# A change to a kernel

A Trainium2 kernel in raw Bass. Each change is traced through the code before it is run; then its result is given, and at the end why.

## The inputs

From the reference program:

~~~python
D_MODEL = 1024
BATCH = 1
SEQ = 1024
DEPTH = 2
DEC_BATCH = 8
DEC_SEQ = 8
PAST_LEN = 2048
PAGE_SIZE = 128
CONV_DIM = D_MODEL // 4
CONV_GROUPS = 4
CONV_W = 3
HG_WIDTH = D_MODEL // 4
HG_HEADS = 4
HG_DK = HG_WIDTH // HG_HEADS
HG_DV = HG_WIDTH // HG_HEADS
HG_CHUNK = 64
ATT_WIDTH = D_MODEL // 2
HEAD_DIM = 64
N_HEADS = ATT_WIDTH // HEAD_DIM
N_KV = 4
KV_WIDTH = N_KV * HEAD_DIM
IDX_HEADS = 8
IDX_DIM = 32
TOPK_MAX = 256
Q_BLOCK = 128
MIX_WIDTH = CONV_DIM + HG_WIDTH + ATT_WIDTH
N_MEM = 256
X_HEADS = 4
X_HEAD_DIM = 128
X_WIDTH = X_HEADS * X_HEAD_DIM
D_FF = 4 * D_MODEL
ROPE_THETA = 10000.0
LN_EPS = 1e-5
DN_ALPHA = (2 * DEPTH) ** 0.25
DN_BETA = (8 * DEPTH) ** -0.25
SPLIT_SIZES = (CONV_DIM, CONV_DIM, CONV_DIM, HG_WIDTH, HG_WIDTH, HG_WIDTH, HG_WIDTH,
               ATT_WIDTH, KV_WIDTH, KV_WIDTH, IDX_HEADS * IDX_DIM, IDX_DIM, IDX_HEADS)
SPLIT_POINTS = tuple(int(s) for s in np.cumsum(SPLIT_SIZES)[:-1])
N_IN = sum(SPLIT_SIZES)
F32 = jnp.float32
~~~

The reference program's inputs, by name, type and shape:

~~~text
x_prompt: float32 [1, 1024, 1024]
x_sample: float32 [8, 8, 1024]
cache_k: float32 [2, 160, 128, 4, 64]
cache_v: float32 [2, 160, 128, 4, 64]
cache_kidx: float32 [2, 160, 128, 32]
state_hgrn: float32 [2, 8, 4, 64, 64]
state_conv: float32 [2, 8, 2, 256]
cache_mem_k: float32 [2, 8, 256, 4, 128]
cache_mem_v: float32 [2, 8, 256, 4, 128]
page_table: int32 [8, 16]
mem_prompt: float32 [1, 256, 1024]
w_in: float32 [2, 1024, 3112]
w_conv: float32 [2, 3, 256]
hg_lb_logits: float32 [2, 256]
hg_norm: float32 [2, 256]
w_out: float32 [2, 1024, 1024]
ln1_g: float32 [2, 1024]
ln1_b: float32 [2, 1024]
w_xq: float32 [2, 1024, 512]
w_xk: float32 [2, 1024, 512]
w_xv: float32 [2, 1024, 512]
w_xo: float32 [2, 512, 1024]
ln2_g: float32 [2, 1024]
ln2_b: float32 [2, 1024]
w_up: float32 [2, 1024, 4096]
w_down: float32 [2, 4096, 1024]
ln3_g: float32 [2, 1024]
ln3_b: float32 [2, 1024]
~~~

## The kernel

This version passes the check below. Parts that the changes do not touch are left out, as marked.

~~~python
from contextlib import ExitStack, contextmanager
import concourse.bass as bass
from concourse import mybir
F32 = mybir.dt.float32
F32R = mybir.dt.float32r
BF16 = mybir.dt.bfloat16
U8 = mybir.dt.uint8
I32 = mybir.dt.int32
ALU = mybir.AluOpType
ACT = mybir.ActivationFunctionType
AX = mybir.AxisListType.X
P = 128
D = 1024
DEPTH = 2
SEQ = 1024
DB, DT = 8, 8
NS = DB * DT
TOK = SEQ + NS
NT = SEQ // P + 1
KC = D // P
# ... lines 21 to 25 left out
IH, ID = 8, 32
NMEM, XH, XD = 256, 4, 128
# ... lines 28 to 35 left out
ALPHA = (2 * DEPTH) ** 0.25
# ... lines 37 to 58 left out
RR = OFF["S"]
class Chain:
    def __init__(self, eng, sem):
        self.eng, self.sem, self.n = eng, sem, 0
# ... lines 63 to 70 left out
def rows(t):
    return P if t < NT - 1 else NS
def build(nc, i, o):
    ctx = ExitStack()
    with ctx:
# ... lines 76 to 80 left out
        par = ctx.enter_context(nc.sbuf_tensor("par", [P, NPAR], F32))
# ... lines 82 to 85 left out
        ps = ctx.enter_context(nc.psum_tensor("ps", [P, 8 * 512], F32))
# ... lines 87 to 90 left out
        def sem(name):
            s = stacks[-1].enter_context(nc.semaphore(name))
            sems.append(s)
            return s
# ... lines 95 to 114 left out
        def bank(n, w=512):
            return ps[:, n * 512:n * 512 + w]
        def tcol(t):
            return slice(t * P, t * P + rows(t))
        ident = cs("ident")
# ... lines 120 to 131 left out
        with nc.Block() as block:
# ... lines 133 to 149 left out
            def _(dve):
# ... lines 151 to 161 left out
                dve.tensor_tensor(stat[:, 8:10], l1, stat[:, 4:6], ALU.subtract).then_inc(s_lb, 1)
# ... lines 163 to 201 left out
        env = dict(nc=nc, i=i, o=o, at=at, cs=cs, bank=bank, tcol=tcol, ps=ps, sem=sem, ident=ident, ident16=ident16,
# ... lines 203 to 221 left out
        with nc.Block() as block:
            @block.sync
            def _(sp):
                X = at("X", 0, NT, D)
                sp.dma_start(o["y_prompt"][0].rearrange("(t p) d -> p t d", p=P), X[:, 0:NT - 1, :]).then_inc(s_yo, 16)
                sp.dma_start(o["y_sample"].rearrange("b t d -> (b t) d"), X[0:NS, NT - 1, :]).then_inc(s_yo, 16)
# ... lines 228 to 237 left out
def topk(e, dve, ch):
    S, M = e["at"]("S", 0, SOFF + SW), e["at"]("M", 0, 2304 + SW)
# ... lines 240 to 309 left out
def index_block(e):
    nc, i, o, at, bank, tcol, sem, layer = (e[k] for k in ("nc", "i", "o", "at", "bank", "tcol", "sem", "layer"))
    ident, w_idx, ps = e["ident"], e["w_idx"], e["ps"]
    X = at("X", 0, NT, D)
# ... lines 314 to 327 left out
    S = at("S", 0, SOFF + SW)
# ... lines 329 to 349 left out
    with nc.Block() as block:
        @block.sync
        def _(sp):
# ... lines 353 to 355 left out
            sp.dma_start(o["y_prompt"][0].rearrange("(t p) d -> p t d", p=P), X[:, 0:NT - 1, :]).then_inc(s_xo, 16)
            sp.dma_start(o["y_sample"].rearrange("b t d -> (b t) d"), X[0:NS, NT - 1, :]).then_inc(s_xo, 16)
# ... lines 358 to 369 left out
        def _(pe):
# ... lines 371 to 381 left out
            def turn(j):
                R = rows(TILES[j])
                pe.wait_ge(s_ro, j + 1)
                if j:
                    pe.wait_ge(s_qk, j)
                for n, src in enumerate((rr[0:R, j % 2, 0:128], rr[0:R, j % 2, 128:256], kr[0:R, j % 2, :])):
                    ins = pe.transpose(bank(5)[:, n * P:n * P + R], src, ident[0:R, 0:R])
                ins.then_inc(s_qp, 1)
# ... lines 390 to 464 left out
        def _(act):
# ... lines 466 to 497 left out
            def summed(m):
# ... lines 499 to 501 left out
                act.copy(S[half, SOFF + 512 * (a % 2):SOFF + 512 * (a % 2) + 512], bank(6)[half, :]).then_inc(s_ss, 1)
            for j, t in enumerate(TILES):
# ... lines 504 to 508 left out
                act.copy(zi[0:R, j % 2, 0:288], bank(4, 296)[0:R, 0:288]).then_inc(s_zi, 1)
                if j:
                    qk(j - 1)
                if j == 1:
                    act.wait_ge(s_wt, 1)
                    act.copy(WS.rearrange("p a s -> p (a s)"), bank(6, 4 * NS)).then_inc(s_ws, 1)
# ... lines 515 to 534 left out
        def _(dve):
# ... lines 536 to 546 left out
            def add(n):
# ... lines 548 to 552 left out
                if t < NT - 1:
                    acc, parts = S[:, off + a:off + b], [(4 * g + h, r[:, n % 2, h * w:(h + 1) * w]) for h in range(4)]
                else:
                    acc = acc_own[0:NS]
                    parts = [(h, r[0:NS, n % 2, h % 4 * w + h // 4 * NS:h % 4 * w + h // 4 * NS + NS]) for h in range(IH)]
# ... lines 558 to 618 left out
SEG = [(0, 384), (384, 768), (768, TOK)]
# ... lines 620 to 625 left out
def mixer_block(e):
    nc, i, o, at, bank, tcol, sem, layer = (e[k] for k in ("nc", "i", "o", "at", "bank", "tcol", "sem", "layer"))
    ident, par, ps = e["ident"], e["par"], e["ps"]
# ... lines 629 to 649 left out
    s_hin, s_oa = sem("hg_state_in"), sem("hg_sample_att_o")
# ... lines 651 to 655 left out
    s_hz, s_ap, s_ad, s_kp, s_ke, s_pp, s_sv, s_op, s_oe = (sem(n) for n in (
# ... lines 657 to 667 left out
    YT = at("A", 0, KC, TOK)
# ... lines 669 to 711 left out
    with nc.Block() as block:
# ... lines 713 to 758 left out
        def _(pe):
# ... lines 760 to 775 left out
            def turn(n, t, chunks):
                R = rows(t)
                pe.wait_ge(s_rot, n + 1)
                if n >= 2:
                    pe.wait_ge(s_re, n - 1)
                for c in range(chunks):
                    ins = pe.transpose(bank(n % 2)[:, c * P:c * P + R], rk[0:R, n % 2, c * P:(c + 1) * P],
                                       ident[0:R, 0:R])
                ins.then_inc(s_rp, 1)
# ... lines 785 to 833 left out
            def tile_out(t):
# ... lines 835 to 846 left out
                for c in range(2):
# ... lines 848 to 855 left out
                    if c:
                        pe.wait_ge(s_oa, 2)
                    for hh in range(2):
                        ins = values(c, hh)
                    ins.then_inc(s_oa, 1)
                    pe.wait_ge(s_oa, 2 * c + 1)
# ... lines 862 to 867 left out
                    if c == 0:
                        ins.then_inc(s_oa, 1)
                ins.then_inc(s_op, 1)
# ... lines 871 to 922 left out
        def _(act):
# ... lines 924 to 926 left out
            def feat():
# ... lines 928 to 932 left out
                p0, x = (f % 2) * 1536, dst[f // 2][:, f % 2, :]
                act.copy(x[:, 0:768].rearrange("p (n s) -> p n s", n=2),
                         ps[:, p0:p0 + 1024].rearrange("p (n s) -> p n s", n=2)[:, :, 0:384])
                act.copy(x[:, 768:TOK], ps[:, p0 + 1024:p0 + 1024 + TOK - 768]).then_inc(s_fe, 1)
            def turned(n, t, chunks):
                act.wait_ge(s_rp, n + 1)
                src = bank(n % 2, chunks * P).rearrange("p (c s) -> p c s", c=chunks)[:, :, 0:rows(t)]
                if chunks == 2:
                    act.copy(kT[:, :, tcol(t)], src).then_inc(s_re, 1)
                else:
                    act.mul(qT[:, :, tcol(t)], src, -(HD ** -0.5)).then_inc(s_re, 1)
            for _ in range(8):
                feat()
            for n in range(2):
                for t in range(NT):
# ... lines 948 to 951 left out
                    if n == 0:
                        act.copy(V[0:R, t, :], bank(6 + u % 2)[0:R, 256:512])
                        act.copy(zk[0:R, u % 2, 0:256], bank(6 + u % 2)[0:R, 0:256]).then_inc(s_ue, 1)
                    else:
                        act.copy(zk[0:R, u % 2, :], bank(6 + u % 2)[0:R, :]).then_inc(s_ue, 1)
# ... lines 957 to 964 left out
            for t in range(NT):
                u, R = 2 * NT + t, rows(t)
                act.wait_ge(s_up, u + 1)
                act.copy(GI[0:R, t, :], bank(6 + u % 2, 256)[0:R, :]).then_inc(s_ue, 1)
# ... lines 969 to 986 left out
            def k_turned(t):
# ... lines 988 to 991 left out
                act.copy(KHT[0:R, t % 2, :], bank(4, 256)[0:R, :]).then_inc(s_ke, 1)
            def o_copied(t):
                R = rows(t)
                act.wait_ge(s_op, t + 1)
# ... lines 996 to 1140 left out
        def _(dve):
# ... lines 1142 to 1175 left out
            def keep_att(t, n):
# ... lines 1177 to 1179 left out
                if n == 0:
# ... lines 1181 to 1184 left out
                    if 6 <= t < NT - 1:
                        dve.wait_ge(s_op, t - 5)
# ... lines 1187 to 1191 left out
            def state(t):
                if t < NT - 1:
# ... lines 1194 to 1196 left out
                    if t >= 1:
                        dve.wait_ge(s_op, t)
# ... lines 1199 to 1207 left out
                dve.wait_ge(s_op, NT)
# ... lines 1209 to 1219 left out
            def unit(t):
# ... lines 1221 to 1259 left out
def attend_block(e):
    nc, i, o, at, bank, tcol, sem, layer = (e[k] for k in ("nc", "i", "o", "at", "bank", "tcol", "sem", "layer"))
    ident, ident16 = e["ident"], e["ident16"]
    qT, kT, V = at("X", 0, 4, TOK), at("X", 4 * TOK, 2, TOK), at("X", 6 * TOK, NT, 256)
    YT = at("A", 0, KC, TOK)
# ... lines 1265 to 1275 left out
    for n, (t, c) in enumerate(units):
        W = (t + 1) * P
# ... lines 1278 to 1287 left out
    parts = [(0, 3), (3, 5), (5, 6), (6, 7), (7, 8)]
# ... lines 1289 to 1308 left out
    with nc.Block() as block:
        @block.sync
        def _(sp):
# ... lines 1312 to 1321 left out
            WO, s_wo = at("W", 0, KC, D), e["s_wo"]
# ... lines 1323 to 1340 left out
        def _(pe):
# ... lines 1342 to 1351 left out
            def turn(q):
                n, tiles = groups[q]
                pe.wait_ge(s_sc, 2 * n + 2)
                if q >= 2:
                    pe.wait_ge(s_ga, q - 1)
                for k, (j, hh) in enumerate(tiles):
                    ins = pe.transpose(bank(4 + q % 2)[:, k * P:(k + 1) * P], Pb[:, buf(n), hh, j * P:(j + 1) * P], ident)
                ins.then_inc(s_tg, 1)
            def values(q):
# ... lines 1361 to 1367 left out
                for k, (j, hh) in enumerate(tiles):
# ... lines 1369 to 1373 left out
            def prompt(p):
# ... lines 1375 to 1378 left out
                for n in range(n0, n1):
                    ahead = of_unit[n + 2] if n + 2 < n1 else []
                    for k, q in enumerate(groups_of[n]):
                        for ci in ahead[k:k + 1]:
                            scores(ci)
                        turn(q)
# ... lines 1385 to 1422 left out
            def sample_turn(bp, g):
# ... lines 1424 to 1428 left out
                for k in range(4 if g < 4 else 1):
                    j = 4 * g + k
                    w = P if j < NPG else NS
                    ins = pe.transpose(bank(4 + m % 2)[0:w, k * P:(k + 1) * P], PS[:, j * P:j * P + w], ident)
# ... lines 1433 to 1447 left out
            def sample_out(bp):
                pe.wait_ge(s_zv, bp + 1)
                pe.transpose(bank(zbank[bp])[:, P:2 * P], YR[:, bp % 2, :], ident).then_inc(s_zw, 1)
            for bp in range(DB // 2):
# ... lines 1452 to 1462 left out
                for g in range(5):
# ... lines 1464 to 1467 left out
                    if g == 1:
                        pe.wait_ge(s_ye, parts[bp][1])
# ... lines 1470 to 1481 left out
        def _(act):
            def exp(n, hh):
                t, c = units[n]
                W = (t + 1) * P
# ... lines 1486 to 1490 left out
            def copy_turned(q):
# ... lines 1492 to 1495 left out
                act.copy(PT[:, q % 4, 0:len(tiles) * P], bank(4 + q % 2, len(tiles) * P)).then_inc(s_ga, 1)
            def copy_out(t):
                act.wait_ge(s_pv, groups_of[4 * t + 3][-1] + 1)
                act.copy(YT[:, 4:8, tcol(t)], bank(6 + t % 2).rearrange("p (c s) -> p c s", c=4)).then_inc(s_ye, 1)
            def prompt(p):
# ... lines 1501 to 1515 left out
                copy_out(parts[p][1] - 1)
            for bp in range(DB // 2):
# ... lines 1518 to 1520 left out
                for g in range(0, 5, 2):
# ... lines 1522 to 1525 left out
                    act.copy(PTS[0:w, 4 * g:4 * g + cnt, :].rearrange("p a b -> p (a b)"),
# ... lines 1527 to 1532 left out
        def _(dve):
# ... lines 1534 to 1558 left out
            def scale(n, hh):
                W = (units[n][0] + 1) * P
# ... lines 1561 to 1590 left out
            def sample_out(bp):
                for k in range(2):
                    part = slice(64 * k, 64 * k + 64)
                    for b2 in range(2):
# ... lines 1595 to 1597 left out
                        ins = dve.tensor_copy(YT[part, 4:8, s0:s0 + DT].rearrange("p (r g) s -> p r g s", r=2),
# ... lines 1599 to 1631 left out
class Norm:
    def __init__(self, e, name, X, lnt):
        self.e, self.X, self.g, self.b = e, X, lnt[:, 0:D], lnt[:, D:2 * D]
        sem = e["sem"]
        self.in_, self.var, self.root, self.unit, self.ready, self.shift = (
# ... lines 1637 to 1640 left out
    def load(self, sp, n, layer):
        sp.dma_start(self.g, lay(self.e["i"]["ln"], layer)[:, n, :].broadcast_to([P, D])).then_inc(self.in_, 16)
        sp.dma_start(self.b, lay(self.e["i"]["ln"], layer)[:, n + 1, :].broadcast_to([P, D])).then_inc(self.in_, 16)
    def stats(self, ch, dve, t):
        R, k = rows(t), t % 2
        for a in range(2):
            ins = dve.bn_stats(self.st[0:R, k, 6 * a:6 * a + 6], self.X[0:R, t, 512 * a:512 * a + 512])
            ch.mark(ins)
        ch.wait()
        mv = self.mv[0:R, 4 * k:4 * k + 4]
        ch(dve.bn_aggr(mv[:, 0:2], self.st[0:R, k, :]))
        dve.tensor_scalar(mv[:, 2:3], mv[:, 1:2], EPS, None, ALU.add).then_inc(self.var, 1)
    def act(self, act, ch, t):
        R, k = rows(t), t % 2
# ... lines 1655 to 1658 left out
    def unit_shift(self, ch, dve, t):
        R, k = rows(t), t % 2
# ... lines 1661 to 1663 left out
        if t >= 2:
            dve.wait_ge(self.unit, t - 1)
# ... lines 1666 to 1669 left out
    def unit_act(self, act, t):
        R, k = rows(t), t % 2
        x = self.X[0:R, t, :]
        act.wait_ge(self.shift, t + 1)
        act.activation(x, x, ACT.Identity, bias=self.rt[0:R, 4 * k + 2:4 * k + 3],
                       scale=self.rt[0:R, 4 * k + 3:4 * k + 4]).then_inc(self.unit, 1)
    def unit_rows(self, ch, dve, t):
        R, k = rows(t), t % 2
        v, r = self.mv[0:R, 4 * k + 2:4 * k + 3], self.rt[0:R, 4 * k + 1:4 * k + 2]
        a, b = self.rt[0:R, 4 * k + 2:4 * k + 3], self.rt[0:R, 4 * k + 3:4 * k + 4]
        dve.wait_ge(self.root, t + 1)
        ch(dve.tensor_scalar(a, r, v, r, ALU.mult, ALU.mult))
        ch(dve.tensor_scalar(a, a, -0.5, 1.5, ALU.mult, ALU.add))
        ch(dve.tensor_scalar(b, r, a, None, ALU.mult))
        x = self.X[0:R, t, :]
        dve.tensor_scalar(x, x, self.mv[0:R, 4 * k:4 * k + 1], b, ALU.subtract, ALU.mult).then_inc(self.unit, 1)
    def pool(self, ch, pool, t):
        R = rows(t)
        x = self.X[0:R, t, :]
        if t == 0:
            pool.wait_ge(self.in_, 32)
# ... lines 1691 to 1696 stand in the diff
    ident, ps = e["ident"], e["ps"]
    X, YT = at("X", 0, NT, D), at("A", 0, KC, TOK)
    WO = at("W", 0, KC, D)
    MT, MKT, WKV = at("W", 0, KC, NMEM), at("W", 0, XH, NMEM), at("W", 2048, KC, 512)
    ln = Norm(e, "ln1", X, at("W", 6144, 2 * D))
    MV, MK = at("W", 8192, 2, 512), at("W", 9216, 2, 512)
# ... lines 1703 to 1708 stand in the diff
    s_mp, s_me, s_mt, s_mte, s_mo = (sem(n) for n in ("mem_done", "mem_copied", "mem_turned", "mem_turn_copied", "mem_out"))
    s_op, s_oa, s_ht, s_he = (sem(n) for n in ("out_done", "out_added", "h_turned", "h_copied"))
    s_wq = e["s_wq"] = sem("w_xq")
    with nc.Block() as block:
        @block.sync
        def _(sp):
            w = lambda n: lay(i[n], layer).rearrange("l (k p) n -> p (l k) n", p=P)
            sp.dma_start(X[:, 0:NT - 1, :], o["y_prompt"][0].rearrange("(t p) d -> p t d", p=P)).then_inc(s_xi[0], 16)
            sp.dma_start(X[0:NS, NT - 1, :], o["y_sample"].rearrange("b t d -> (b t) d")).then_inc(s_xi[1], 16)
            sp.wait_ge(s_wlo, KC)
            ln.load(sp, 0, layer)
            sp.dma_start(MT, i["memT"].rearrange("(k p) m -> p k m", p=P)).then_inc(s_m[0], 16)
            sp.dma_start(WKV, w("w_xk")).then_inc(s_m[1], 16)
            sp.wait_ge(s_mp, 2)
            sp.dma_start(WKV, w("w_xv")).then_inc(s_m[2], 16)
            sp.wait_ge(s_mp, 4)
            sp.dma_start(WKV, w("w_xq")).then_inc(s_wq, 16)
            sp.wait_ge(s_me, 4)
            sp.dma_start(lay(o["mem_k"], layer).rearrange("l b (m p) d -> p (l b m) d", p=P), MK).then_inc(s_mo, 16)
            sp.dma_start(lay(o["mem_v"], layer).rearrange("l b (m p) d -> p (l b m) d", p=P), MV).then_inc(s_mo, 16)
            sp.wait_ge(s_mo, 32)
        @block.tensor
        def _(pe):
            def memory(n):
                if n % 2 == 0:
                    pe.wait_ge(s_m[1 + n // 2], 16)
                if n >= 2:
                    pe.wait_ge(s_me, n - 1)
                for k in range(KC):
                    ins = pe.matmul(bank(6 + n % 2), MT[:, k, (n % 2) * P:(n % 2 + 1) * P], WKV[:, k, :],
                                    start=(k == 0), stop=(k == KC - 1))
# ... lines 1740 to 1746 stand in the diff
                    for c in range(4):
                        k = 4 * half + c
                        ins = pe.transpose(bank(4 + half)[:, c * P:c * P + R], X[0:R, t, k * P:(k + 1) * P],
                                           ident[0:R, 0:R])
                    ins.then_inc(s_ht, 1)
            def product(t, k):
                R = rows(t)
                yh, yl = YH[t % 2][:, k, 0:R], YL[t % 2][:, k, 0:R]
                for p, (y, w) in enumerate(((yh, WH), (yh, WL), (yl, WH))):
                    for a in range(2):
                        ins = pe.matmul(bank(2 * (t % 2) + a)[0:R, :], y, w[:, k, 512 * a:512 * a + 512],
# ... lines 1758 to 1772 stand in the diff
                if t == 4:
                    pe.wait_ge(s_m[0], 16)
# ... lines 1775 to 1786 stand in the diff
            act.preload_act_table_set("natural_log_exp_and_others")
            def memory(n):
                act.wait_ge(s_mp, n + 1)
                act.copy((MK, MV)[n // 2][:, n % 2, :], bank(6 + n % 2)).then_inc(s_me, 1)
            def hcopy(t):
                for half in range(2):
                    act.wait_ge(s_ht, 2 * t + half + 1)
# ... lines 1794 to 1810 stand in the diff
                    mix_high(t + 2)
                ln.act(act, ch, t)
                if t >= 2:
                    hcopy(t - 2)
# ... lines 1815 to 1831 stand in the diff
        def _(dve):
# ... lines 1833 to 1862 stand in the diff
    ident, ps = e["ident"], e["ps"]
    X, HT = at("X", 0, NT, D), at("A", 0, KC, TOK)
    WQ = at("W", 2048, KC, 512)
    MV, MKT = at("W", 8192, 2, 512), at("W", 0, XH, NMEM)
    QX = at(RR, 0, XH, TOK)
    r0 = XH * TOK
    WO = at(RR, r0 + 11776, 4, D)
    QM = at(RR, r0, DB, XH, NS)
    SK = [at(*x, XH, NMEM) for x in ((RR, r0 + 2048), (RR, r0 + 3072), ("W", 9216), ("W", 1024))]
    SV = [at(*x, 2, 512) for x in ((RR, r0 + 4096), (RR, r0 + 5120), ("W", 6144), ("W", 7168))]
    Pb, PT = at(RR, r0 + 6144, 2, XH * NMEM), at(RR, r0 + 8192, 2 * XH, P)
    OT = at(RR, r0 + 9216, XH, P)
    ln = Norm(e, "ln2", X, at(RR, r0 + 9728, 2 * D))
    NM, RS, RI = e["stat"][:, 0:8], e["stat"][:, 8:16], e["stat"][:, 16:24]
    s_wq, s_wo = e["s_wq"], sem("w_xo")
    s_sk, s_sv = [sem(f"mem_keys{n}") for n in range(4)], [sem(f"mem_values{n}") for n in range(4)]
    s_qp, s_qe, s_qm = (sem(n) for n in ("xq_done", "xq_copied", "xq_masked"))
# ... lines 1880 to 1882 left out
    s_gv, s_ge, s_gt, s_gc, s_l8 = (sem(n) for n in (
        "xo_rows_done", "xo_rows_copied", "xo_rows_turned", "xo_picked_dve", "ln2_sample_rows"))
    SV += [x.rearrange("p h m -> p (h m)").rearrange("p (a n) -> p a n", a=2) for x in SK]
    PB8 = at(RR, r0 + 8192, 2, DB, XH * DT)
    OG = Pb[:, 1, :].rearrange("p (g n) -> p g n", g=2)
    def pick(h):
        src = ps[:, 1024:2048].rearrange("p (g h j r q) -> p g h j r q", g=2, h=XH, j=4, r=XH)[:, :, h, :, h, :]
        return OT[:, h, 0:NS].rearrange("p (g j q) -> p g j q", g=2, j=4), src
    with nc.Block() as block:
        @block.sync
        def _(sp):
            sp.dma_start(WO, lay(i["w_xo"], layer).rearrange("l (k p) n -> p (l k) n", p=P)).then_inc(s_wo, 16)
            ln.load(sp, 2, layer)
# ... lines 1896 to 1898 left out
            def values_in(b):
                sp.dma_start(SV[b], lay(i["mem_v"], layer)[:, b].rearrange("l (a p) d -> p (l a) d", p=P)
                             ).then_inc(s_sv[b % 4], 16)
            for b in range(4):
                keys_in(b)
                values_in(b)
            for b in range(4, DB):
                sp.wait_ge(s_sb, b - 3)
                keys_in(b)
            sp.wait_ge(s_sb, DB)
            for b in range(4, DB):
# ... lines 1910 to 1923 stand in the diff
                R = rows(t)
                if t:
                    pe.wait_ge(s_ex, t)
                if t < NT - 1:
                    for h in range(XH):
                        ins = pe.matmul(ps[:, h * NMEM:(h + 1) * NMEM], QX[:, h, tcol(t)], MKT[:, h, :],
                                        start=True, stop=True)
                else:
                    pe.wait_ge(s_qm, 1)
                    for b in range(DB):
                        pe.wait_ge(s_sk[b % 4], 16 * (b // 4 + 1))
                        for h in range(XH):
                            ins = pe.matmul(ps[0:R, h * NMEM:(h + 1) * NMEM], QM[:, b, h, :], SK[b % 4][:, h, :],
# ... lines 1937 to 1940 left out
            def turn(t):
                R = rows(t)
                if t < NT - 1:
                    pe.wait_ge(ln.ready, t + 1)
                else:
                    pe.wait_ge(s_l8, 1)
                for half in range(2):
                    if 2 * t + half >= 1:
                        pe.wait_ge(s_he, 2 * t + half)
                    for c in range(4):
                        k = 4 * half + c
                        ins = pe.transpose(bank(7)[:, c * P:c * P + R], X[0:R, t, k * P:(k + 1) * P], ident[0:R, 0:R])
                    ins.then_inc(s_ht, 1)
            def turn_p(t):
# ... lines 1955 to 1958 left out
                for n in range(8):
                    ins = pe.transpose(bank(2 + n // 4)[:, (n % 4) * P:(n % 4) * P + R],
                                       Pb[0:R, t % 2, n * P:(n + 1) * P], ident[0:R, 0:R])
                ins.then_inc(s_tp, 1)
            def values(t):
# ... lines 1964 to 1966 left out
                if t < NT - 1:
                    for h in range(XH):
# ... lines 1969 to 1972 left out
                else:
# ... lines 1974 to 1984 left out
                    for g in range(2):
                        pe.wait_ge(s_ge, g + 1)
                        for h in range(XH):
                            ins = pe.transpose(bank(2 + g)[:, h * P:(h + 1) * P], OG[:, g, h * P:(h + 1) * P], ident)
                    ins.then_inc(s_gt, 1)
            def project(t):
# ... lines 1991 to 2000 left out
                for k in range(XH):
                    for a in range(2):
                        ins = pe.matmul(bank(5 + a)[0:R, :], OT[:, k, 0:R], WO[:, k, 512 * a:512 * a + 512],
                                        start=(k == 0), stop=(k == XH - 1))
                ins.then_inc(s_xp, 1)
            scores(0)
            for t in range(NT + 3):
                if t + 1 < NT:
                    scores(t + 1)
                if t < NT:
                    turn_p(t)
                if 1 <= t <= NT:
                    project(t - 1)
                if t < NT:
                    values(t)
                if t >= 3:
                    turn(t - 3)
        @block.scalar
        def _(act):
            ch = chains(e, act, "act")
# ... lines 2021 to 2030 stand in the diff
                if t >= 2:
                    act.wait_ge(s_tp, t - 1)
                for h in range(XH):
                    ins = act.activation(Pb[0:R, k, h * NMEM:(h + 1) * NMEM], ps[0:R, h * NMEM:(h + 1) * NMEM],
                                         ACT.Exp, bias=NM[0:R, 4 * k + h:4 * k + h + 1],
                                         accum_out=RS[0:R, 4 * k + h:4 * k + h + 1])
                ins.then_inc(s_ex, 1)
            def hcopy(t):
                for half in range(2):
                    act.wait_ge(s_ht, 2 * t + half + 1)
                    act.copy(HT[:, 4 * half:4 * half + 4, tcol(t)],
                             bank(7).rearrange("p (c s) -> p c s", c=4)[:, :, 0:rows(t)]).then_inc(s_he, 1)
            exp(0)
            for t in range(NT + 3):
                if t < NT:
# ... lines 2046 to 2051 left out
                    if t < NT - 1:
                        act.copy(PT, ps[:, 1024:2048].rearrange("p (n s) -> p n s", n=8)).then_inc(s_te, 1)
                    else:
                        for a in range(2):
                            act.copy(PB8[:, a].rearrange("p b (h q) -> p h b q", h=XH),
                                     ps[:, 1024:2048].rearrange("p (h a b q) -> p h a b q", h=XH, a=2, q=DT
                                                                )[:, :, a, 0:DB, :]).then_inc(s_te, 1)
                    if t < NT - 1:
# ... lines 2060 to 2062 left out
                        act.copy(OT[:, :, 0:R], bank(4).rearrange("p (h s) -> p h s", h=XH)[:, :, 0:R]
                                 ).then_inc(s_pe, 1)
                    else:
                        for g in range(2):
                            act.wait_ge(s_gv, g + 1)
                            act.copy(OG[:, g, :], bank(g)).then_inc(s_ge, 1)
                        act.wait_ge(s_xp, t)
                        act.wait_ge(s_gt, 1)
                        for h in range(2):
                            act.copy(*pick(h)).then_inc(s_pe, 1)
                if 2 <= t < NT + 2:
                    ln.act(act, ch, t - 2)
# ... lines 2075 to 2078 left out
        def _(pool):
            ch = chains(e, pool, "pool")
            ch(pool.memset(at(RR, r0, DB * XH * NS), 0.0))
            pool.wait_ge(s_qe, XH)
            for b in range(DB):
                c = slice(b * DT, (b + 1) * DT)
                ch.mark(pool.tensor_copy(QM[:, b, :, c], QX[:, :, SEQ + b * DT:SEQ + (b + 1) * DT]))
            ch.wait()
            pool.engine_nop().then_inc(s_qm, 1)
            for t in range(NT - 1):
                ln.pool(ch, pool, t)
            keep(e, ch, "pool")
        @block.vector
        def _(dve):
            ch = chains(e, dve, "dve")
            def rowmax(t):
# ... lines 2095 to 2101 left out
                dve.tensor_reduce(NM[0:R, 4 * k:4 * k + 4], ps[0:R, 0:1024].rearrange("p (h m) -> p h m", h=XH), AX,
                                  ALU.max, negate=True).then_inc(s_mx, 1)
            def scale(t):
# ... lines 2105 to 2107 left out
                p = Pb[0:R, k, :].rearrange("p (h m) -> p h m", h=XH)
                dve.tensor_tensor(p, p, RI[0:R, 4 * k:4 * k + 4].unsqueeze(2).broadcast_to([R, XH, NMEM]),
# ... lines 2110 to 2112 left out
            for t in range(NT + 2):
# ... lines 2114 to 2116 left out
                if t == NT:
                    ln.unit_rows(ch, dve, t - 2)
                    dve.wait_ge(s_gt, 1)
                    for h in range(2, XH):
                        dve.tensor_copy(*pick(h)).then_inc(s_gc, 1)
                if 1 <= t <= NT:
                    R = rows(t - 1)
                    dve.wait_ge(s_xp, t)
                    dve.scalar_tensor_tensor(X[0:R, t - 1, :], X[0:R, t - 1, :], ALPHA, ps[0:R, 2560:3584],
                                             ALU.mult, ALU.add).then_inc(s_xa, 1)
                    dve.wait_ge(s_xa, t)
                    ln.stats(ch, dve, t - 1)
                if t >= 2 and t != NT:
                    ln.unit_rows(ch, dve, t - 2)
            x = X[0:NS, NT - 1, :]
            dve.wait_ge(ln.in_, 32)
            dve.wait_ge(ln.unit, NT)
            ch(dve.tensor_tensor(x, x, ln.g[0:NS], ALU.mult))
            dve.tensor_tensor(x, x, ln.b[0:NS], ALU.add).then_inc(s_l8, 1)
# ... lines 2136 to 2139 left out
FFN_PARTS = 2 * (KC * TOK + FFC * TOK + FFC * D + KC * P)
LN3_POOL = [0, 1, 2, 3, 4, 6]
def ffn_block(e):
    nc, i, o, at, bank, tcol, sem, layer = (e[k] for k in ("nc", "i", "o", "at", "bank", "tcol", "sem", "layer"))
    ps = e["ps"]
    X, HT = at("X", 0, NT, D), at("A", 0, KC, TOK)
    WU = [at(NHEAD, 0, KC, FFC * P), at("A", 0, KC, FFC * P)]
    WD = at("A", 2048, FFC, D)
    SQ = [at("A", 4096, TOK), at(NHEAD, 2048, TOK)]
    ln = Norm(e, "ln3", X, at("A", 4096 + TOK, 2 * D))
    parts, n = [], 0
    for c, w in ((KC, TOK), (FFC, TOK), (FFC, D), (KC, P)):
        parts.append([e["parts"][:, n + k * c * w:n + (k + 1) * c * w].rearrange("p (a b) -> p a b", a=c)
                      for k in range(2)])
        n += 2 * c * w
    (HH, HL), _, (DH, DL), (WH, WL) = parts
    UU = e["parts"][:, 2 * KC * TOK:2 * KC * TOK + 2 * FFC * TOK].rearrange("p (a b) -> p a b", a=FFC)
# ... lines 2157 to 2164 left out
    with nc.Block() as block:
        @block.sync
        def _(sp):
# ... lines 2168 to 2176 left out
            ln.load(sp, 4, layer)
# ... lines 2178 to 2189 left out
        def _(pe):
            with pe.Fori(0, FFG // 2) as g2:
                for n in range(2):
                    for c in range(FFC):
                        if c == 0:
                            pe.wait_ge(s_ad, g2 * (2 * NT) + (n * NT + AD0 - 1))
                        for half in range(2):
# ... lines 2197 to 2199 left out
                            for k in range(4 * half, 4 * half + 4):
                                for w, h in ((WH, HH), (WH, HL), (WL, HH)):
                                    for b, (x, y) in enumerate(SEG):
# ... lines 2203 to 2234 left out
        def _(act):
            ch = chains(e, act, "act")
            for k in range(KC - 2):
                act.copy(HH[:, k, :], HT[:, k, :]).then_inc(s_th, 1)
            with act.Fori(0, FFG // 2) as g2:
                for n in range(2):
                    def up_high(c, half):
                        act.wait_ge(s_ub, g2 * (4 * FFC) + (2 * (FFC * n + c) + half - 1 + UB0))
                        ks = slice(4 * half, 4 * half + 4)
                        act.copy(WH[:, ks, :], WU[n][:, ks, c * P:(c + 1) * P]).then_inc(s_hi, 1)
                    def down_high(c):
                        act.copy(DH[:, c, :], WD[:, c, :]).then_inc(s_dhi, 1)
# ... lines 2247 to 2255 left out
                    for c in range(FFC):
                        def square_high(b):
                            x, y = SEG[b]
                            act.wait_ge(s_sq, g2 * (6 * FFC) + (3 * (FFC * n + c) + b + 1))
                            act.copy(UH[:, c, x:y], SQ[c][:, x:y]).then_inc(s_qh, 1)
                        act.wait_ge(s_ub, g2 * (4 * FFC) + (2 * (FFC * n + c) + 2 + UB0))
                        for b, (x, y) in enumerate(SEG):
# ... lines 2263 to 2267 left out
            for t in range(NT + 1):
                if t < NT:
                    ln.act(act, ch, t)
                if t:
                    ln.unit_act(act, t - 1)
            keep(e, ch, "act")
        @block.gpsimd
        def _(pool):
            ch = chains(e, pool, "pool")
            for k in range(KC - 2, KC):
                pool.tensor_copy(HH[:, k, :], HT[:, k, :]).then_inc(s_tp, 1)
            with pool.Fori(0, FFG // 2) as g2:
                for n in range(2):
                    def up_low(c, half):
                        pool.wait_ge(s_hi, g2 * (4 * FFC) + (2 * (FFC * n + c) + half + 1))
                        ks = slice(4 * half, 4 * half + 4)
                        pool.tensor_tensor(WL[:, ks, :], WU[n][:, ks, c * P:(c + 1) * P], WH[:, ks, :], ALU.subtract
                                           ).then_inc(s_uh, 1)
                    def down_low(c):
                        pool.wait_ge(s_dhi, g2 * (2 * FFC) + (FFC * n + c + 1))
                        pool.tensor_tensor(DL[:, c, :], WD[:, c, :], DH[:, c, :], ALU.subtract).then_inc(s_dl, 1)
# ... lines 2289 to 2294 left out
            for t in LN3_POOL:
                ln.pool(ch, pool, t)
            keep(e, ch, "pool")
        @block.vector
        def _(dve):
# ... lines 2300 to 2303 left out
            for k in range(KC):
# ... lines 2305 to 2308 left out
                dve.tensor_tensor(HL[:, k, :], HT[:, k, :], HH[:, k, :], ALU.subtract).then_inc(s_tl, 1)
            for t in range(NT):
                R = rows(t)
                ch.mark(dve.tensor_scalar(X[0:R, t, :], X[0:R, t, :], ALPHA, None, ALU.mult))
            ch.mark(dve.memset(X[NS:P, NT - 1, :], 0.0))
            ch.wait()
            def group(g2, n, last):
                dve.wait_ge(s_ad, g2 * (2 * NT) + (n * NT + AD0))
                for c in range(FFC):
                    def low(b):
                        x, y = SEG[b]
                        dve.wait_ge(s_qh, g2 * (6 * FFC) + (3 * (FFC * n + c) + b + 1))
                        z = min(y, SEQ)
                        dve.tensor_tensor(ULP[:, c, x:z], SQ[c][:, x:z], UH[:, c, x:z], ALU.subtract
                                          ).then_inc(s_ql, 1)
                        if y == TOK:
                            dve.tensor_tensor(ULS[:, c, :], SQ[c][:, SEQ:TOK], UHS[:, c, :], ALU.subtract
                                              ).then_inc(s_ql, 1)
                    for b, (x, y) in enumerate(SEG):
# ... lines 2328 to 2333 left out
                for t in range(NT):
                    dve.wait_ge(s_dn, g2 * (2 * NT) + (n * NT + t + 1 + DN0))
                    b0 = (6, 0)[t % 2] * 512
                    dve.tensor_tensor(X[:, t, :], X[:, t, :], ps[:, b0:b0 + 1024], ALU.add).then_inc(s_ad, 1)
                    if last:
                        dve.wait_ge(s_ad, (FFG - 1) * NT + t + 1 + AD0)
                        if t == NT - 1:
                            fold = SQ[0][0:NS, 0:D]
                            ch(dve.tensor_copy(fold, X[NS:P, t, :]))
                            ch(dve.tensor_tensor(X[0:NS, t, :], X[0:NS, t, :], fold, ALU.add))
                        ln.stats(ch, dve, t)
                        if t:
                            ln.unit_shift(ch, dve, t - 1)
# ... lines 2347 to 2351 left out
            ln.unit_shift(ch, dve, NT - 1)
            for t in range(NT):
                if t not in LN3_POOL:
                    ln.pool(ch, dve, t)
            keep(e, ch, "dve")
def constants():
# ... lines 2358 to 2363 left out
    put("ident", np.eye(P, dtype=f4))
# ... lines 2365 to 2392 left out
    for n, s in enumerate(LEVELS):
# ... lines 2394 to 2396 left out
_OUTS = [("y_prompt", (1, SEQ, D)), ("y_sample", (DB, DT, D)),
# ... lines 2398 to 2433 left out
    ins = {k: nc.dram_tensor("in_" + k, v.shape, mybir.dt.from_np(v.dtype), kind="ExternalInput").ap()
           for k, v in arrays.items()}
# ... lines 2436 to 2446 left out
~~~

## The check

Each version is built for the chip and then run in the instruction-level simulator with its race detector on. The run must end, and the outputs must be finite and agree with the reference within bounds. A version can fail by a data race, a semaphore race, a deadlock, NaN or inf, wrong values, a read of memory that it has not written, or a refusal by the build. The simulator fills memory that was never written with NaN and refuses most reads of bytes that still belong to an earlier tile.

## Change 1, to the kernel above

~~~diff
--- before.py
+++ after.py
@@ -1691,6 +1691,7 @@
         pool.wait_ge(self.unit, t + 1)
         ch(pool.tensor_tensor(x, x, self.g[0:R], ALU.mult))
         pool.tensor_tensor(x, x, self.b[0:R], ALU.add).then_inc(self.ready, 1)
+XQB = [(2, 3, 0), (5, 6, 7)]
 OUT_PARTS = 2 * KC * D + 4 * KC * P
 def out_block(e):
     nc, i, o, at, bank, tcol, sem, layer = (e[k] for k in ("nc", "i", "o", "at", "bank", "tcol", "sem", "layer"))
@@ -1703,6 +1704,10 @@
     part = lambda n, w: e["parts"][:, n:n + KC * w].rearrange("p (a b) -> p a b", a=KC)
     WH, WL = part(0, D), part(KC * D, D)
     YH, YL = ([part(2 * KC * D + (2 * n + b) * KC * P, P) for b in range(2)] for n in range(2))
+    YH0, YL0 = (e["parts"][:, 2 * KC * D + 2 * n * KC * P:2 * KC * D + (2 * n + 2) * KC * P] for n in range(2))
+    def first_two(y, k):
+        return y.rearrange("p (b a s) -> p b a s", b=2, a=KC)[:, :, k, :]
+    s_l8 = sem("ln1_sample_rows")
     s_wh, s_wlo, s_yh, s_yl = sem("w_out_high"), sem("w_out_low"), sem("mix_high"), sem("mix_low")
     s_m = [sem(f"mem_in{n}") for n in range(3)]
     s_wo, s_xi = e["s_wo"], [sem(f"x_back{n}") for n in range(2)]
@@ -1740,7 +1745,10 @@
                 ins.then_inc(s_mp, 1)
             def turn(t):
                 R = rows(t)
-                pe.wait_ge(ln.ready, t + 1)
+                if t < NT - 1:
+                    pe.wait_ge(ln.ready, t + 1)
+                else:
+                    pe.wait_ge(s_l8, 1)
                 if t:
                     pe.wait_ge(s_he, 2 * t)
                 for half in range(2):
@@ -1758,15 +1766,20 @@
                                         start=(k == 0 and p == 0), stop=(k == KC - 1 and p == 2))
                 if k == KC - 1:
                     ins.then_inc(s_op, 1)
-            for k in range(KC):
+            for k in range(KC // 2):
+                pe.wait_ge(s_yl, k + 1)
                 pe.wait_ge(s_wlo, k + 1)
                 for t in range(2):
-                    if k == 0:
-                        pe.wait_ge(s_yl, t + 1)
+                    product(t, k)
+            for t in range(2):
+                for k in range(KC // 2, KC):
+                    if t == 0:
+                        pe.wait_ge(s_yl, k + 1)
+                        pe.wait_ge(s_wlo, k + 1)
                     product(t, k)
             for t in range(2, NT):
                 pe.wait_ge(s_oa, t - 1)
-                pe.wait_ge(s_yl, t + 1)
+                pe.wait_ge(s_yl, KC + t - 1)
                 for k in range(KC):
                     product(t, k)
                 turn(t - 2)
@@ -1775,12 +1788,17 @@
                 if t in (4, 6):
                     memory(t - 4)
                     memory(t - 3)
-            turn(NT - 2)
-            turn(NT - 1)
             for m in range(2):
                 for h in range(XH):
-                    ins = pe.transpose(bank(m)[:, h * P:(h + 1) * P], MK[:, m, h * P:(h + 1) * P], ident)
+                    ins = pe.transpose(bank(6 + m)[:, h * P:(h + 1) * P], MK[:, m, h * P:(h + 1) * P], ident)
                 ins.then_inc(s_mt, 1)
+            turn(NT - 2)
+            pe.wait_ge(s_wq, 16)
+            pe.wait_ge(s_oa, NT - 1)
+            for k in range(KC):
+                for n, (a, b) in enumerate(SEG[0:2]):
+                    pe.matmul(bank(XQB[0][n], b - a), WKV[:, k, 0:P], YT[:, k, a:b], start=(k == 0), stop=(k == KC - 1))
+            turn(NT - 1)
         @block.scalar
         def _(act):
             ch = chains(e, act, "act")
@@ -1794,17 +1812,16 @@
                     act.copy(YT[:, 4 * half:4 * half + 4, tcol(t)],
                              bank(4 + half).rearrange("p (c s) -> p c s", c=4)[:, :, 0:rows(t)]).then_inc(s_he, 1)
             def mix_high(t):
-                if t >= 2:
-                    act.wait_ge(s_op, t - 1)
+                act.wait_ge(s_op, t - 1)
                 act.copy(YH[t % 2][:, :, 0:rows(t)], YT[:, :, tcol(t)]).then_inc(s_yh, 1)
+            def first_high(k):
+                act.copy(first_two(YH0, k), YT[:, k, 0:2 * P].rearrange("p (b s) -> p b s", b=2)).then_inc(s_yh, 1)
             def weights_high(k):
                 if k % 4 == 0:
                     act.wait_ge(s_wo[k // 4], layer * (16, 64)[k // 4] + (16, 64)[k // 4])
                 act.copy(WH[:, k, :], WO[:, k, :]).then_inc(s_wh, 1)
-            mix_high(0)
-            weights_high(0)
-            mix_high(1)
-            for k in range(1, KC):
+            for k in range(KC):
+                first_high(k)
                 weights_high(k)
             for t in range(NT):
                 if t + 2 < NT:
@@ -1815,17 +1832,17 @@
                 if t in (4, 6):
                     memory(t - 4)
                     memory(t - 3)
+            for m in range(2):
+                act.wait_ge(s_mt, m + 1)
+                act.copy(MKT[:, :, m * P:(m + 1) * P], bank(6 + m).rearrange("p (h s) -> p h s", h=XH)
+                         ).then_inc(s_mte, 1)
             hcopy(NT - 2)
             hcopy(NT - 1)
-            for m in range(2):
-                act.wait_ge(s_mt, m + 1)
-                act.copy(MKT[:, :, m * P:(m + 1) * P], bank(m).rearrange("p (h s) -> p h s", h=XH)
-                         ).then_inc(s_mte, 1)
             keep(e, ch, "act")
         @block.gpsimd
         def _(pool):
             ch = chains(e, pool, "pool")
-            for t in range(NT):
+            for t in range(NT - 1):
                 ln.pool(ch, pool, t)
             keep(e, ch, "pool")
         @block.vector
@@ -1833,30 +1850,33 @@
             ch = chains(e, dve, "dve")
             ch.mark(dve.tensor_scalar(e["kvrow"][:, :], e["kvrow"][:, :], float(NPHYS * P), None, ALU.add))
             def mix_low(t):
-                dve.wait_ge(s_yh, t + 1)
+                dve.wait_ge(s_yh, KC + t - 1)
                 dve.tensor_tensor(YL[t % 2][:, :, 0:rows(t)], YT[:, :, tcol(t)], YH[t % 2][:, :, 0:rows(t)],
                                   ALU.subtract).then_inc(s_yl, 1)
-            mix_low(0)
             for k in range(KC):
+                dve.wait_ge(s_yh, k + 1)
+                dve.tensor_tensor(first_two(YL0, k), YT[:, k, 0:2 * P].rearrange("p (b s) -> p b s", b=2),
+                                  first_two(YH0, k), ALU.subtract).then_inc(s_yl, 1)
                 dve.wait_ge(s_wh, k + 1)
                 dve.tensor_tensor(WL[:, k, :], WO[:, k, :], WH[:, k, :], ALU.subtract).then_inc(s_wlo, 1)
-                if k == 0:
-                    mix_low(1)
             dve.wait_ge(s_xi[0], 16)
             dve.wait_ge(s_xi[1], 16)
-            for t in range(NT + 1):
-                if t < NT:
-                    R = rows(t)
-                    if 1 <= t < NT - 1:
-                        mix_low(t + 1)
-                    dve.wait_ge(s_op, t + 1)
-                    ins = dve.scalar_tensor_tensor(X[0:R, t, :], X[0:R, t, :], ALPHA,
-                                                   ps[0:R, 1024 * (t % 2):1024 * (t % 2) + 1024], ALU.mult, ALU.add)
-                    ins.then_inc(s_oa, 1)
-                    dve.wait_ge(s_oa, t + 1)
-                    ln.stats(ch, dve, t)
-                if t:
-                    ln.unit_rows(ch, dve, t - 1)
+            for t in range(NT):
+                R = rows(t)
+                dve.wait_ge(s_op, t + 1)
+                dve.scalar_tensor_tensor(X[0:R, t, :], X[0:R, t, :], ALPHA,
+                                         ps[0:R, 1024 * (t % 2):1024 * (t % 2) + 1024], ALU.mult, ALU.add
+                                         ).then_inc(s_oa, 1)
+                dve.wait_ge(s_oa, t + 1)
+                ln.stats(ch, dve, t)
+                if t + 2 < NT:
+                    mix_low(t + 2)
+                ln.unit_rows(ch, dve, t)
+            x = X[0:NS, NT - 1, :]
+            dve.wait_ge(ln.in_, 32)
+            dve.wait_ge(ln.unit, NT)
+            ch(dve.tensor_tensor(x, x, ln.g[0:NS], ALU.mult))
+            dve.tensor_tensor(x, x, ln.b[0:NS], ALU.add).then_inc(s_l8, 1)
             keep(e, ch, "dve")
 def cross_block(e):
     nc, i, o, at, bank, tcol, sem, layer = (e[k] for k in ("nc", "i", "o", "at", "bank", "tcol", "sem", "layer"))
@@ -1910,14 +1930,14 @@
                 values_in(b)
         @block.tensor
         def _(pe):
-            pe.wait_ge(s_wq, 16)
             for c in range(XH):
                 if c >= 2:
                     pe.wait_ge(s_qe, c - 1)
                 for k in range(KC):
                     for n, (a, b) in enumerate(SEG):
-                        ins = pe.matmul(bank(3 * (c % 2) + n, b - a), WQ[:, k, c * P:(c + 1) * P], HT[:, k, a:b],
-                                        start=(k == 0), stop=(k == KC - 1))
+                        if c or n == 2:
+                            ins = pe.matmul(bank(XQB[c % 2][n], b - a), WQ[:, k, c * P:(c + 1) * P], HT[:, k, a:b],
+                                            start=(k == 0), stop=(k == KC - 1))
                 ins.then_inc(s_qp, 1)
             pe.wait_ge(s_qe, XH)
             def scores(t):
@@ -2021,10 +2041,10 @@
             act.preload_act_table_set("natural_log_exp_and_others")
             for c in range(XH):
                 act.wait_ge(s_qp, c + 1)
-                p0 = (c % 2) * 1536
+                p0 = 512 * XQB[c % 2][0]
                 act.mul(QX[:, c, 0:768].rearrange("p (n s) -> p n s", n=2),
                         ps[:, p0:p0 + 1024].rearrange("p (n s) -> p n s", n=2)[:, :, 0:384], XD ** -0.5)
-                act.mul(QX[:, c, 768:TOK], ps[:, p0 + 1024:p0 + 1024 + TOK - 768], XD ** -0.5).then_inc(s_qe, 1)
+                act.mul(QX[:, c, 768:TOK], bank(XQB[c % 2][2], TOK - 768), XD ** -0.5).then_inc(s_qe, 1)
             def exp(t):
                 R, k = rows(t), t % 2
                 act.wait_ge(s_mx, t + 1)
~~~

### Trace

1. Hunks in order.
- `XQB = [(2, 3, 0), (5, 6, 7)]` is new: a PSUM bank table.
- `YH0`, `YL0`, `first_two` and semaphore `s_l8` are new in `out_block`.
- PE `turn` for tile 8 waits on `s_l8`.
- PE products: k 0-3 interleave tiles 0 and 1, then k 4-7 run per tile. `s_yl` is counted as KC + t - 1.
- MK transposes move from banks 0,1 to 6,7, ahead of `turn(NT-2)`. New matmuls write banks 2,3 from `WKV` and `YT`.
- ACT: `first_high(k)` and `weights_high(k)` alternate, and the MKT copies move before `hcopy(7)`.
- Pool drops tile 8.
- DVE: first lows per k, a reordered loop, and gain and shift for tile 8.
- `cross_block`: the `s_wq` wait goes, c=0 computes only n=2, banks follow XQB, and ACT reads follow.

2. Views. `YH` is parts at 2·KC·D + b·1024, and `YL` starts 2048 later. `YH0` (n=0) spans the first 2048 elements and `YL0` (n=1) the next 2048. `first_two` splits 2048 as b=2, a=8, s=128 and picks k, giving [P, 2, 128]. That is `YH[b][:, k, :]` for both b. The source `YT[:, k, 0:256]` as (b s) has the same shape. `SEG` is defined above `out_block`, and the semaphore name "ln1_sample_rows" differs from "ln2_sample_rows".

3. Start-up counts. ACT raises `s_yh` to 1..8, with `s_wh` alternating. DVE at k waits `s_yh` k+1, raises `s_yl` to k+1, waits `s_wh` k+1, and raises `s_wlo` to k+1. PE at k=0 waits `s_yl` 1 and `s_wlo` 1, and runs both tiles. At k=4..7 with t=0 it waits for 5..8, and t=1 needs nothing further. Tile 0's k=7 gives `s_op` 1 and tile 1's gives 2. Each accumulation has its own pair of banks (0,1 and 2,3), so the interleave breaks no group.

4. Buffer reuse at tile 2. `mix_high(2)` waits `s_op` 1. That product followed `s_yl` 8, so every first low has read `YH0` and tile 0 has been consumed. `s_yh` becomes 9. `mix_low(2)` waits KC+1 = 9 and runs after DVE's `s_op` 1 wait, so `YL[0]` is free. PE for t=2 waits `s_oa` 1 and `s_yl` 9. For tile 3, `mix_high(3)` waits `s_op` 2 and `mix_low(3)` waits 10. For tile 8, `mix_low(8)` at t=6 waits 15, PE waits `s_yl` 15, and `s_op` is already at 7.

5. Can the reordered DVE loop deadlock? At t, DVE does the add, `stats(t)` (raising `var`), `mix_low(t+2)`, then `unit_rows(t)`, which waits `root` t+1. ACT at t does `mix_high(t+2)` on `s_op` t+1, then `ln.act(t)` on `var`, then `hcopy(t-2)`. DVE's wait for `s_yh` comes after `s_op` t+1, which is all ACT needs at that point. `hcopy(t-2)` needs PE's product(t), hence `mix_low(t)` from DVE iteration t-2, then `turn(t-2)` on `ready` t-1, from `unit_rows(t-2)`. Nothing there waits on a later ACT iteration. The inner lines of `ln.act` are left out; a wait there on `unit` of an older tile would be met even earlier than before, since the unit now runs in its own iteration.

6. Does `hcopy` overwrite YT columns still needed by the mix? `turn(t-2)` follows product(t) in PE order, which waited for `mix_low(t)`. Columns of tile t-2 have been read by the low and, on ACT itself, the high. Tiles 0 and 1 were read by k=7.

7. MK transposes into banks 6 and 7. `memory(2)` and `memory(3)` left results there, to be copied by ACT. Is there a wait for `s_me` 3 and 4? PE's last direct wait is `s_me` 2, in `memory(3)`. That covers MK itself, written by memory copies 0 and 1, but not the banks. The loop's `turn(6)` at t=8 waits `s_he` 12, which is `hcopy(5)`, issued in ACT iteration 7. The copies of memory 2 and 3 are issued in iteration 6. The Trainium skill describes ScalarE as strict FIFO, and engine-attached increments fire on completion, so the later copy's increment covers the earlier reads. The wait `s_he` 2*t closes this indirectly.

8. MKT copies. They write W 0..1023, overlapping MT at W 0..2047. `s_mt` comes from a PE instruction after all memory matmuls, and the skill has PE matmuls completing in program order. MK at 9216, WKV at 2048..6143 and the gains at 6144..8191 are disjoint. The output DMAs only read MK and MV.

9. New matmuls, banks 2 and 3. Tile 7 used these banks; its DVE add raises `s_oa` to 8 = NT-1, which PE waits for. Tile 8's banks are 0 and 1. Weights: the w_xq DMA follows `s_mp` 4 and PE waits `s_wq` 16. Data: columns 0..767 are tiles 0..5. `turn(7)` waited `s_he` 14, so tiles 0..6 are copied. `hcopy(7)` may run alongside but writes columns 896..1023. Outputs are 384 wide, each within one bank, with start at k=0 and stop at k=7. `turn(8)` writes banks 4 and 5, so banks 2 and 3 stay intact.

10. End of `out_block`. ACT after `hcopy(6)` waits `s_mt` 1 and 2, given before `turn(7)`; then `hcopy(7)`, then `hcopy(8)`. PE `turn(8)` waits `s_l8` 1 and `s_he` 16, the latter from `hcopy(7)`. No cycle forms. SP's w_xq load depends on `s_mp` 4 from t=6 only.

11. Tile 8's affine. Pool now gives `ready` up to 8, and the last wait on it is `turn(7)`, for 8. DVE waits `ln.in_` 32 and `ln.unit` 9 (nine `unit_rows`), multiplies through `ch`, adds, and raises `s_l8`. Shapes are [64, 1024], all in SBUF and starting at partition 0. The only Pool work on those rows is gone, so no double application occurs.

12. Statistics slots. `unit_rows(t)` reads `mv` of k=t%2 before `stats(t+2)` rewrites it on the same engine, with DVE's own waits on its later increments (`s_oa` and `ch`) in the full iteration between. ACT rewrites `rt` only after `var` t+3, raised by `stats(t+2)`, which comes after that unit.

13. `cross_block` for c=0. n=2 writes bank 0 with 320 columns, `ins` is defined, and `s_qp` becomes 1. ACT reads `p0` = 1024, banks 2 and 3, then bank 0. c=1 writes 5,6,7; ACT reads 2560..3583 and bank 7. c=2 waits `s_qe` 1 before reusing 2,3,0, and c=3 waits 2 for 5,6,7. Scores in banks 0,1 follow `s_qe` XH. WQ and WKV are both `at("W", 2048, KC, 512)`, HT and YT both `at("A", 0, KC, TOK)`, and c=0's weights are columns 0:P. The dropped wait is replaced by the same engine's earlier wait.

14. Does anything clobber banks 2,3 or race on 0 and 5-7 between blocks? The previous version already let PE write banks 0 and 1 at the start of `cross_block` while relying on the block end for ACT's MKT reads, with no PE wait on `s_mte`. Banks 5,6,7 here have their last ACT reads in `out_block` too, and c=1 relies on the same block end. `keep` is not printed, but its arguments are only `e`, a chain and an engine name.

15. Weighing. Every changed count resolves, and no cycle or unguarded bank appears. The riskiest new access is the MK transposes into banks 6 and 7, closed by `pe.wait_ge(s_he, 2 * t)` in `turn(6)`. Next is the carried accumulation in banks 2 and 3, closed by `pe.wait_ge(s_oa, NT - 1)`. The forecast is a pass.

Verdict before the run: it passes the check (chance of passing: 88 in 100).

### Result

The version passed the check. It also gave the right result on a Trainium2 chip.

## Why change 1 passed

A near version failed with a semaphore race:

~~~text
SemaphoreRace: DVE (I-9513) increments semaphore 213:ln1_ready from 8 to 9 and is not ordered after PE (I-9089)'s wait for it >= 7, which can be met by Pool (I-9301) (incremented it to 7) and also by this update: on hardware the wait may pass after either.
~~~

From that version to this one:

~~~diff
--- before.py
+++ after.py
@@ -1708,4 +1708,5 @@
     def first_two(y, k):
         return y.rearrange("p (b a s) -> p b a s", b=2, a=KC)[:, :, k, :]
+    s_l8 = sem("ln1_sample_rows")
     s_wh, s_wlo, s_yh, s_yl = sem("w_out_high"), sem("w_out_low"), sem("mix_high"), sem("mix_low")
     s_m = [sem(f"mem_in{n}") for n in range(3)]
@@ -1745,5 +1746,8 @@
             def turn(t):
                 R = rows(t)
-                pe.wait_ge(ln.ready, t + 1)
+                if t < NT - 1:
+                    pe.wait_ge(ln.ready, t + 1)
+                else:
+                    pe.wait_ge(s_l8, 1)
                 if t:
                     pe.wait_ge(s_he, 2 * t)
@@ -1869,5 +1873,9 @@
                     mix_low(t + 2)
                 ln.unit_rows(ch, dve, t)
-            ln.pool(ch, dve, NT - 1)
+            x = X[0:NS, NT - 1, :]
+            dve.wait_ge(ln.in_, 32)
+            dve.wait_ge(ln.unit, NT)
+            ch(dve.tensor_tensor(x, x, ln.g[0:NS], ALU.mult))
+            dve.tensor_tensor(x, x, ln.b[0:NS], ALU.add).then_inc(s_l8, 1)
             keep(e, ch, "dve")
 def cross_block(e):
~~~

The easiest place to break was the move of tile 8's gain and shift from Pool to DVE. The near version used `ln.pool(ch, dve, NT - 1)`, which increments `ln.ready`, while Pool still increments it for tiles 0 to 7. For tile 8 `ln.pool` waits for `ln.unit` and not for `ln.in_`, which it waits for only at `t == 0`, and `ln.unit` is DVE's own counter. That wait does not make DVE's update follow Pool or PE's wait in `turn(6)`. Product 8 precedes `turn(6)` on PE, so DVE can finish tile 8 while PE waits there for 7. If Pool had then done only six tiles, DVE's increment would make 7 and PE could transpose tile 6 before Pool finished it. That reading of harm is not run.

The message names this pair: DVE takes `ln1_ready` from 8 to 9, unordered after PE's wait for `>= 7`, which Pool or DVE can meet. The rule, one wait met by different unordered increments, comes from the message.

In this version DVE increments only `s_l8`, and `turn(8)` alone waits for it with `pe.wait_ge(s_l8, 1)`. `ln.ready` has one writer, Pool, up to 8, and its last wait is `turn(7)`'s for 8. In the kernel before the change Pool did all nine tiles, so one engine's order protected the count. The run passed in the simulator and gave the right result on the chip.

The trace in hindsight. The forecast was right. Step 11 decided it: Pool raises `ready` to 8, `turn(7)` waits for 8, and DVE raises `s_l8`. It did not ask what a second writer of `ready` would do, which is the near version's fault, so the reason for the new semaphore was left unstated. The recount confirms `s_yl` 15 for tile 8, `s_he` 12 in `turn(6)`, `s_oa` 8 before the matmuls in banks 2 and 3, and 320 columns in bank 0. Step 5 rested partly on the left-out lines of `ln.act` and step 14 on the unprinted `keep` and block end. The pass settles both doubts for this version.

To carry over. When one tile of a counted loop moves to another engine, check whether that engine also increments the loop's semaphore: unless its increment is ordered after the earlier waits or after the increments they count, it can stand in for one the first engine still owes.
